# A change to a kernel

A Trainium2 kernel in raw Bass. Each change is traced through the code before it is run; then its result is given, and at the end why.

## The inputs

From the reference program:

~~~python
D_MODEL = 2048
BATCH = 1
SEQ = 256
DEPTH = 1
CTX_LEN = 256
GRID_W = 64
HEAD_DIM = 128
DA_HEADS = 8
DA_HALF = HEAD_DIM // 2
MLA_HEADS = 8
MLA_NOPE = 128
MLA_ROPE = 64
MLA_V = 128
Q_RANK = 384
KV_RANK = 256
ROPE_DIM = 64
ROPE_BASE = 10000.0
D_FF = 5632
CONV_W = 3
N_MOD = 6
EPS = 1e-6
Q_BLOCK = 128
DA_WIDTH = DA_HEADS * HEAD_DIM
MLA_WIDTH = MLA_HEADS * MLA_V
MIX_WIDTH = DA_WIDTH + MLA_WIDTH
MLA_QK = MLA_NOPE + MLA_ROPE
IN_WIDTH = 3 * DA_WIDTH + Q_RANK + KV_RANK + MLA_ROPE
DA_SCALE = 1.0 / math.sqrt(DA_HALF)
MLA_SCALE = 1.0 / math.sqrt(MLA_QK)
DEPTH_2 = 2
DN_QK_HEADS = 8
DN_V_HEADS = 16
DN_DK = 128
DN_DV = 128
DN_CONV = 4
DN_CHUNK = 64
SW_HEADS = 8
SW_PATTERNS = ((128, 1), (512, 4), (2048, 16))
SW_GROUPS = 3
SW_BLOCK = 128
ROPE_THETA = 500000.0
ROPE_DIM_2 = HEAD_DIM // 4
SC_WIDTH = 3072
SC_CONV = 3
A_Q = DN_QK_HEADS * DN_DK
A_K = DN_QK_HEADS * DN_DK
A_V = DN_V_HEADS * DN_DV
A_Z = A_V
B_Q = SW_GROUPS * SW_HEADS * HEAD_DIM
B_Z = B_V
def setup_inputs(seed=0):
    out = dict(first_inputs(seed))
    for name, value in second_inputs(seed + 1).items():
        if name != "x":
            out[name + "_2"] = value
    return out
def setup_inputs(seed=0):
    import zlib
    import numpy as np
    out = dict(_drawn_inputs(seed))
    spreads = {}
    factors = {'norm1_w': 4.827,
     'q_norm_w': 8.0,
     'kv_norm_w': 8.0,
     'lambda_q1': 4.41,
     'lambda_q2': 64.0,
     'lambda_k2': 3.883,
     'subln_w': 3.724,
     'conv_b': 8.0,
     'norm2_w': 4.902}
    for name, (base, spread) in spreads.items():
        noise = np.random.default_rng([zlib.crc32(name.encode()), seed]).standard_normal(out[name].shape)
        drawn = base * np.exp(spread * noise) if base else spread * noise
        out[name] = __import__('jax').numpy.asarray(drawn.astype(out[name].dtype))
    for name, factor in factors.items():
        out[name] = (out[name] * factor).astype(out[name].dtype)
    return out
~~~

## The kernel

This version passes the check below. Parts that the changes do not touch are left out, as marked.

~~~python
import math
from contextlib import ExitStack
import numpy as np
import concourse.bass as bass
from concourse import mybir
F32 = mybir.dt.float32
F32R = mybir.dt.float32r
ALU = mybir.AluOpType
ACT = mybir.ActivationFunctionType
AX = mybir.AxisListType.X
P = 128
SEQ = 256
TILES = SEQ // P
D = 2048
KT = D // P
CHUNK = 512
CT = CHUNK // P
GROUP = 4
RING = 4
EPS = 1e-6
HEADS = 8
HD = 128
HALF = HD // 2
DA_W = HEADS * HD
NOPE, ROPE, VD = 128, 64, 128
Q_RANK, KV_RANK = 384, 256
OFF_K, OFF_V, OFF_CQ = DA_W, 2 * DA_W, 3 * DA_W
# ... lines 28 to 32 left out
DA_SCALE = 1.0 / math.sqrt(HALF)
MLA_SCALE = 1.0 / math.sqrt(NOPE + ROPE)
# ... lines 35 to 38 left out
SW_GROUPS, SW_HEADS = 3, 8
# ... lines 40 to 44 left out
W_BQ = SW_GROUPS * SW_HEADS * HD
W_RAW = DN_V * DN_D + W_BQ + 3 * SW_HEADS * HD
SW_SCALE = HD ** -0.5
SC_W = 3072
SC_KT = SC_W // P
MASKED = -1.0e30
# ... lines 51 to 57 stand in the diff
ADA_ORDER = tuple(part * ADA_COLS + c for c in range(ADA_COLS) for part in (1, 0)) + tuple(
    part * ADA_COLS + c for part in (2, 3, 4, 5) for c in range(ADA_COLS))
N_ADA = 2 * ADA_COLS
HYBRID = (("conv0", 1), ("gates", 1), ("conv_a", 3), ("raw_a", 6), ("conv_b", 4), ("raw_b", 10))
# ... lines 62 to 67 left out
class Count:
    def __init__(self, engine, sem):
        self.engine, self.sem, self.n, self.loop_at = engine, sem, 0, None
    def begin(self, i, first, per_turn):
        self.loop_at = (i, first, per_turn, self.n)
    def end(self, last):
        i, first, per_turn, start = self.loop_at
# ... lines 75 to 77 left out
    def done(self, instruction):
        self.n += 1
        instruction.then_inc(self.sem, 1)
        if self.loop_at is None:
            self.engine.wait_ge(self.sem, self.n)
        else:
            i, first, per_turn, _ = self.loop_at
            self.engine.wait_ge(self.sem, (i - first) * per_turn + self.n)
class Layer:
    def __init__(self, w, chunks, groups, pieces, accs, k0=0, both=False):
        self.w, self.chunks, self.groups, self.k0, self.both = w, chunks, groups, k0, both
        self.p0, self.c0 = pieces, accs
# ... lines 90 to 94 left out
def build_program(nc, A, out):
    with ExitStack() as ctx:
        sems = {}
        def sem(name):
            if name not in sems:
                sems[name] = ctx.enter_context(nc.semaphore(name))
            return sems[name]
# ... lines 102 to 104 left out
        def place(name, shape, dt=F32, at=None):
            size = (int(np.prod(shape[1:])) * 4 + 31) // 32 * 32
            off = top[0] if at is None else at
            if at is None:
                top[0] += size
            assert off % 32 == 0 and off + size <= base + SBUF_BYTES, (name, off + size - base - SBUF_BYTES)
            return nc.alloc_sbuf_tensor_at(name, shape, dt, offset=off)
        def region(start, end):
            pos = [start]
# ... lines 114 to 123 left out
        a_hi = place("a_hi", [P, KT, SEQ], F32R)
        a_lo = place("a_lo", [P, KT, SEQ], F32R)
# ... lines 126 to 129 left out
        X = place("X", [P, TILES, D])
        S0 = top[0]
        stg = [place(f"stg{i}", [P, TILES, CHUNK]) for i in range(2)]
# ... lines 133 to 141 stand in the diff
        sel2 = place("sel2", [P, 2])
        sel4 = place("sel4", [P, CT, CT])
        ps = ctx.enter_context(nc.psum_tensor("ps", [P, 8, CHUNK], F32))
        pos = 0
        C = {}
        for name, n in PACKED_COLS:
# ... lines 148 to 151 left out
        sh1 = col[:, pos + 2 * KT:pos + 4 * KT].rearrange("p (k j) -> p k j", j=2)
        pos += 4 * KT
        for name in ("sh2", "s2", "m2"):
            C[name] = col[:, pos:pos + 16]
            pos += 16
        C["eps"] = col[:, pos:pos + 1]
# ... lines 158 to 163 stand in the diff
            nonlocal pieces, accs
            layers[name] = Layer(w, chunks, k_groups(n_k, n_groups), pieces, accs, k0, both)
            pieces, accs = layers[name].p1, layers[name].c1
        layer("wo", A["w_o"][0], 4, KT, 4)
        layer("up0", A["w_up"][0], 12, KT, 4)
        layer("down0", A["w_down"][0], 4, 24, 8, k0=0)
# ... lines 170 to 172 left out
        for name, chunks in HYBRID:
# ... lines 174 to 180 left out
        PROJ = dram("proj", (2 * SEQ, IN_W))
        PQ = dram("proj_q", (SEQ, HEADS * (NOPE + ROPE)))
        PKV = dram("proj_kv", (2 * SEQ, HEADS * (NOPE + VD)))
# ... lines 184 to 187 left out
        GROW = dram("gate_rows", (DN_V, SEQ))
        n_sys = DN_V * SEQ // DN_CHUNK
        AM = dram("delta_a", (DN_V, TILES, P, DN_CHUNK))
        QM = dram("delta_qk", (DN_V, TILES, P, DN_CHUNK))
        UM = dram("delta_u", (DN_V, TILES, P, DN_CHUNK))
        def load_piece(sp, L, p, kt, n_k, c_at, ncols=CHUNK, i=None, step=0):
# ... lines 194 to 200 left out
        def load_chunk(sp, L, n, c_at, ncols=CHUNK, i=None, step=0, skip=0):
# ... lines 202 to 204 left out
        def split_hi(act, L, n, g, ncols=CHUNK, i=None, step=0):
# ... lines 206 to 211 left out
        def split_lo(dve, L, n, g, ncols=CHUNK, i=None, step=0):
# ... lines 213 to 218 left out
        def split_chunk(split, eng, L, n, ncols=CHUNK, i=None, step=0, hooks={}, skip=0):
            for g in range(L.per):
                if g in hooks:
                    hooks[g]()
                if g >= skip:
                    split(eng, L, n, g, ncols, i, step)
            if "end" in hooks:
                hooks["end"]()
        def acc_pair(c):
            return 2 * (c % 2)
# ... lines 229 to 231 left out
        def matmul_chunk(pe, L, n, c, acts, ncols=CHUNK, i=None, step=0, cstep=0, hooks={}):
# ... lines 233 to 253 left out
        def chunk_done(eng, L, n, i=None, step=0):
            eng.wait_ge(sem("piece_used"), at(L.p0 + (n + 1) * L.per, i, step))
        def tile_of(buf, first=0):
# ... lines 257 to 261 left out
        LATE_ORDER = tuple(part * ADA_COLS + c for part in (3, 4, 2) for c in range(ADA_COLS))
# ... lines 263 to 271 left out
        BH, BL = B0 + KT * SEQ * 4, B0 + (MIX_KT + KT) * SEQ * 4
# ... lines 273 to 334 left out
        def ada_out(dve, chain, M):
            part, c = divmod(ADA_ORDER[M], ADA_COLS)
# ... lines 337 to 344 left out
                chain.done(nc.vector.scalar_tensor_tensor(m1[:, kt, :], scol[:], 1.0, pair(C["norm1_w"]), ALU.add, ALU.mult))
# ... lines 346 to 354 left out
        def z_flip(pe, j):
# ... lines 356 to 360 left out
            for k in range(2):
                c = slice((kt + k) * P, (kt + k + 1) * P)
                for t in range(TILES):
                    src, right = (ctx_in[t][:, c], diag_c[:, t, :]) if of_ctx else (X[:, t, c], diag[:, t, :])
# ... lines 365 to 382 left out
        def h_low(dve, j):
            hi, lo = h_split(j)
            dve.wait_ge(sem("flip_hi"), j + 1)
            nc.vector.tensor_tensor(lo, tmp_f(j), hi.bitcast(F32), ALU.subtract).then_inc(sem("flip_lo"), 1)
# ... lines 387 to 435 left out
                        proj_hi(act, 2)
        def ada_dve(dve, chain):
# ... lines 438 to 443 stand in the diff
                for j in range(first, last):
                    h_form(dve, j)
# ... lines 446 to 471 left out
            ada_out(dve, chain, 6)
            ada_copy(dve, 7)
# ... lines 474 to 480 stand in the diff
        def flips_before(name):
            return sum(list(FLIPS.values())[:list(FLIPS).index(name)])
        def wait_rms(eng, name):
            eng.wait_ge(sem("norm_rms"), NORMS.index(name) + 1)
        def wait_diag(eng, name):
# ... lines 486 to 491 stand in the diff
                                     ).then_inc(sem("norm_ss"), 1)
                act.wait_ge(sem("norm_ss"), TILES * NORMS.index(name) + t + 1)
            nc.scalar.activation(stat[:, s_at:s_at + len(srcs)], stat[:, s_at:s_at + len(srcs)], ACT.Sqrt,
                                 bias=C["eps"], scale=1.0 / n_ch).then_inc(sem("norm_rms"), 1)
        sq = place("sq_scratch", [P, D], at=S0)
        def sq_scratch(n):
            return sq[:, 0:n]
        def norm_diag_dve(dve, name, n, s_at, chain, diag=diag):
# ... lines 500 to 512 left out
        def flip_pe(pe, name, src, n_pairs, right, first_wait):
# ... lines 514 to 516 left out
        def flip_hooks(pe, L, name, src, right, first_wait, ready=None):
            n_pairs = FLIPS[name]
# ... lines 519 to 528 left out
            def before(g):
                if g == 0:
                    first_wait()
# ... lines 532 to 544 stand in the diff
                for k in range(2):
                    kt = 2 * j + k
                    f = tmp_f(j)[:, k, :]
                    src = ps[:, 4 + j % 2, k * SEQ:(k + 1) * SEQ]
                    if shift is None:
                        last = nc.vector.tensor_scalar(f, src, scale(kt), None, ALU.mult)
                    else:
                        last = nc.vector.tensor_scalar(f, src, scale(kt), shift(kt), ALU.mult, ALU.add)
                last.then_inc(sem("flip_f"), 1)
                if j >= 1:
                    low(j - 1)
            low(n_pairs - 1)
        def flip_act(act, name, n_pairs, hi):
            for j in range(n_pairs):
                act.wait_ge(sem("flip_f"), flips_before(name) + j + 1)
                nc.scalar.activation(hi[:, 2 * j:2 * j + 2, :], tmp_f(j), ACT.Copy).then_inc(sem("flip_hi"), 1)
        def tmp_f(j):
            return tmp[:, j % 2, :].rearrange("p (k s) -> p k s", k=2)
        def c_of(name, first=0):
            return lambda kt: C[name][:, first + kt:first + kt + 1]
# ... lines 565 to 567 left out
        CHUNKS = (
# ... lines 569 to 594 left out
        def piece(p):
            j, g = PIECES[p]
            kind, w, c0, ncols, both, _ = CHUNKS[j]
            kt, n_k = GROUPS[kind][g]
            return w[kt * P:(kt + n_k) * P, c0:c0 + ncols].rearrange("(k p) n -> p k n", p=P), n_k, ncols
        def proj_load(sp, p):
            src, n_k, ncols = piece(p)
# ... lines 602 to 633 left out
        def gate_bias_load(sp, which):
            part = (2, 5)[which]
            sp.dma_start(gate_bias[which][0:CT, :], A["b_ada"][0, part * D:(part + 1) * D].rearrange("(r n) -> r n", n=CHUNK)
                         ).then_inc(sem("gate_b_in"), 16)
        def proj_hi(act, p):
            _, n_k, ncols = piece(p)
# ... lines 640 to 649 left out
        def proj_lo(dve, p):
            _, n_k, ncols = piece(p)
# ... lines 652 to 663 left out
        def store_act(act, j):
            kind, _, c0, w, both, dst = CHUNKS[j]
# ... lines 666 to 688 left out
        def store_dve(dve, j):
            kind, _, _, w, both, _ = CHUNKS[j]
# ... lines 691 to 709 left out
            nc.scalar.activation(cols, cols, ACT.Sqrt, bias=C["eps"], scale=1.0 / n).then_inc(sem("lat_rms"), 1)
# ... lines 711 to 734 left out
        def lat_evict(dve, ms):
            for k, m in enumerate(ms):
                _, name, r = lat_source(m, 0)
# ... lines 738 to 775 left out
        def late_total(pe, M):
            pe.wait_ge(sem("late_used"), UNITS * (M + 1))
            part, c = divmod(LATE_ORDER[M], ADA_COLS)
# ... lines 779 to 786 left out
        def late_out(dve, chain, M):
            part, c = divmod(LATE_ORDER[M], ADA_COLS)
# ... lines 789 to 800 left out
                chain.done(nc.vector.scalar_tensor_tensor(C["m2"], C["s2"], 1.0, C["norm2_w"], ALU.add, ALU.mult))
# ... lines 802 to 827 left out
        def tile_list(tiles, first, k0=0):
# ... lines 829 to 898 left out
        WO = layers["wo"]
# ... lines 900 to 905 left out
        def att_load_qk(eng, h, i=None):
# ... lines 907 to 920 left out
        def att_load_v(sp, h, i=None):
# ... lines 922 to 1007 left out
        def rotate(chain, name, parts, i=None):
# ... lines 1009 to 1026 left out
        def att_rope(pool, chain, h, i=None):
# ... lines 1028 to 1089 left out
        def att_wt(pe, u, i=None):
# ... lines 1091 to 1094 left out
            src = ex[u % 2][:, 0, :] if latent else wt[u % 2][:]
# ... lines 1096 to 1115 left out
        def over_heads(eng, emit, chain=None, per=0):
# ... lines 1117 to 1161 left out
        def att_exp(act, u, i=None):
# ... lines 1163 to 1167 left out
            for j in range(1 if latent else 2):
                last = nc.scalar.activation(ex[par][:, j, :], ps[:, bank(u // 2, par) if latent else 2 * par + j, :], ACT.Exp,
                                            bias=mx[par][:, 2 + j:3 + j], scale=MLA_SCALE if latent else DA_SCALE,
                                            accum_out=mx[par][:, 4 + j:5 + j])
# ... lines 1172 to 1200 left out
            nc.scalar.activation(ssum[:], ssum[:], ACT.Sqrt, bias=C["eps"], scale=1.0 / HD).then_inc(sem("act_once"), 1)
        def att_max(dve, chain, u, i=None):
# ... lines 1203 to 1210 left out
        def att_weights(dve, chain, u, i=None):
# ... lines 1212 to 1239 left out
        def lambda_dve(dve, chain):
            dve.wait_ge(sem("lam_in"), 16 * 4)
            chain.done(nc.vector.tensor_tensor(lam_in[:, 0:4:2, :], lam_in[:, 0:4:2, :], lam_in[:, 1:4:2, :], ALU.mult))
            nc.vector.reduce_sum(lamt[:, 2:4], lam_in[:, 0:4:2, :], AX).then_inc(sem("at_dve"), 1)
# ... lines 1244 to 1285 left out
                nc.vector.tensor_scalar(C["subln_w"], C["subln_w"], 1.0 - LAMBDA_INIT, None, ALU.mult
                                        ).then_inc(sem("at_dve"), 1)
                dve.wait_ge(sem("at_dve"), 4)
        gate = [place(f"gate{i}", [P, CHUNK], at=S0 + i * CHUNK * 4) for i in range(2)]
        gated = tmp
        def gate_load(sp, m, which, n):
            if m >= 2:
                sp.wait_ge(sem("res_mul"), m - 1)
# ... lines 1294 to 1300 stand in the diff
            g = gate[m % 2][:].unsqueeze(1).to_broadcast([P, TILES, CHUNK])
# ... lines 1302 to 1314 stand in the diff
            sp.wait_ge(sem("at_dve"), 3)
            for n in range(4):
                gate_load(sp, n, 0, n)
                for g, (kt, n_k) in enumerate(WO.groups if n else ()):
                    load_piece(sp, WO, WO.p0 + n * WO.per + g, kt, n_k, n * CHUNK)
                    if g % 2:
                        g2_load(sp, G2_ATT + 2 * n + g // 2)
        def wo_pe(pe, hooks):
# ... lines 1323 to 1334 stand in the diff
                    for a in range(first, first + count):
                        g2_add(dve, G2_ATT + 2 * n + a // ADA_COLS, a % ADA_COLS)
                hooks = {1: lambda: adds(0), 2: lambda: adds(2), 3: lambda: (residual(dve, chain, WO, n - 1, n - 1), adds(4)),
                         "end": lambda: adds(6)} if n else {"end": lambda: adds(0, 8)}
                split_chunk(split_lo, dve, WO, n, hooks=hooks, skip=3 if n == 0 else 0)
        UP = [layers["up0"], layers["up1"]]
        DOWN = [layers["down0"], layers["down1"]]
        for L in UP:
# ... lines 1343 to 1353 left out
        def up_copy(act, q, n, i=None):
# ... lines 1355 to 1362 left out
            nc.scalar.activation(stg[n % 2][:], ps[:, acc_pair(c):acc_pair(c) + 2, :], ACT.Copy
                                 ).then_inc(sem(f"acc_free{c % 2}"), 1)
        def up_flip(pe, q, n, i=None):
            c = UP[q].c0 + n
            done = ff_pair(q, n // 2)
            pe.wait_ge(sem(f"acc_free{c % 2}"), at(c // 2 + 1, i, 1))
# ... lines 1369 to 1375 left out
        def up_conv(dve, chain, q, j, i=None):
# ... lines 1377 to 1384 left out
            src = [ps[:, 4 + k // 2, (k % 2) * SEQ:(k % 2 + 1) * SEQ] for k in range(CT)]
# ... lines 1386 to 1416 left out
        def up_pe(pe, q, hooks={}):
# ... lines 1418 to 1424 left out
        def up_act(act, q, skip, first_hook=None):
# ... lines 1426 to 1434 left out
        def up_dve(dve, chain, q, skip, first_hooks={}):
# ... lines 1436 to 1444 left out
        def down_pe(pe, q):
# ... lines 1446 to 1451 left out
            first = next(g for g, (kt, n) in enumerate(L.groups) if kt + n > last * CT)
            pe.wait_ge(sem("ff_lo"), ff_pair(q, last))
            for n in range(4):
                matmul_chunk(pe, L, n, L.c0 + n, [mix], hooks={first: own_inputs} if n == 0 else {})
        def down_act(act, q):
            L, U = DOWN[q], UP[q]
# ... lines 1458 to 1472 stand in the diff
                load_chunk(sp, L, n, n * CHUNK)
                if n == 0:
                    sp.wait_ge(sem("ff_flip0"), ff_pair(q, UP[q].chunks // 2 - 1) + 1)
                    sp.wait_ge(sem("ff_flip1"), ff_pair(q, UP[q].chunks // 2 - 1) + 1)
                gate_load(sp, 4 + 4 * q + n, 1, n)
        final_w = place("final_w_sb", [P, D], at=B0)
        def final_sp(sp):
# ... lines 1480 to 1493 stand in the diff
        HYB_NAMES = [name for name, chunks in HYBRID for n in range(chunks)]
        S_GT = HYB_NAMES.index("gates")
        CONV_AT = [s for s, name in enumerate(HYB_NAMES) if name.startswith("conv")]
        RAW_AT = [s for s, name in enumerate(HYB_NAMES) if name.startswith("raw")]
# ... lines 1498 to 1514 left out
        def wait_stored(eng, s):
            for par in range(2):
                eng.wait_ge(sem(f"hy_stored{par}"), stored_by(par, s))
# ... lines 1518 to 1520 left out
        def acc_freed(s):
            return sem(f"acc_free{acc_of(s) % 2}"), acc_of(s) // 2 + 1
# ... lines 1523 to 1543 left out
        egl = put("egl", [P, 2 * TILES, NH])
        def hyb_load(sp, s, g):
            L, n = HYB[s]
# ... lines 1547 to 1552 stand in the diff
                    q = 4 * s + g
                    if q == 9:
# ... lines 1555 to 1565 left out
                    if q == Q_END - 20:
# ... lines 1567 to 1570 left out
                        sp.dma_start(sw_c[:], tok(A["const_sw_c"])).then_inc(sem("sw_tab"), 16)
                        sp.dma_start(sw_n[:], tok(A["const_sw_s"])).then_inc(sem("sw_tab"), 16)
# ... lines 1573 to 1579 left out
        def cv_copy(act, s):
# ... lines 1581 to 1583 left out
            freed, _ = acc_freed(s)
            a = acc_pair(acc_of(s))
            nc.scalar.activation(stg[s % 2][:], ps[:, a:a + 2, :], ACT.Copy).then_inc(freed, 1)
# ... lines 1587 to 1599 left out
        def causal_conv(dve, chain, weights, taps):
            src = [ps[:, 4 + k // 2, (k % 2) * SEQ:(k % 2 + 1) * SEQ] for k in range(CT)]
# ... lines 1602 to 1639 left out
        def qk_squares(act, s):
# ... lines 1641 to 1643 left out
            for t in range(TILES):
                for j in range(CT):
                    last = nc.scalar.activation(sq_qk[:, t, j, :], stg[s % 2][:, t, j * DN_D:(j + 1) * DN_D], ACT.Square,
                                                accum_out=r_qk[:, t, n * CT + j:n * CT + j + 1])
            last.then_inc(sem("qk_ss"), 1)
        def raw_store(act, s):
# ... lines 1650 to 1655 left out
            nc.scalar.activation(stg[s % 2][:], ps[:, a:a + 2, :], ACT.Silu if m in GATED else ACT.Copy).then_inc(freed, 1)
            act.wait_ge(freed, count)
            act.dma_start(tok(RAW[:, m * CHUNK:(m + 1) * CHUNK]), stg[s % 2][:]).then_inc(sem(f"hy_stored{s % 2}"), 16)
# ... lines 1659 to 1687 left out
        def hyb_act(act):
            for s, (L, n) in enumerate(HYB):
                for g in range(4):
                    hyb_act_at(act, s, g)
                    if s or g == 3:
                        split_hi(act, L, n, g, in_columns(s)[1])
        def hyb_dve_at(dve, chain, s, g, steps):
            q = 4 * s + g
            if g == 0 and s - 3 in CONV_AT:
                cv_out(dve, s - 3)
            if g == 3 and s - 2 in CONV_AT:
# ... lines 1699 to 1704 stand in the diff
                gates_dve_3(dve, chain)
            if q == 30:
# ... lines 1707 to 1713 left out
            if q == Q_END - 2:
                for _ in steps:
                    pass
                nc.vector.memset(stat[:, 20:21], 0.0).then_inc(sem("solved"), 1)
# ... lines 1718 to 1758 left out
        def gates_sp(sp):
            sp.wait_ge(sem("x3"), 1)
            sp.dma_start(a_log[:], A["dn_a_log_2"].to_broadcast([P, NH])).then_inc(sem("gates_in"), 16)
# ... lines 1762 to 1774 left out
            nc.scalar.activation(G["sp"][:], G["t0"][:], ACT.Ln, bias=1.0).then_inc(sem("g_act"), 1)
# ... lines 1776 to 1781 left out
            nc.scalar.activation(r_qk[:], r_qk[:], ACT.Sqrt, bias=C["eps"]).then_inc(sem("g_act"), 1)
# ... lines 1783 to 1811 left out
            chain.done(nc.vector.scalar_tensor_tensor(G["sp"][:], G["z"][:], 0.0, G["sp"][:], ALU.max, ALU.add))
# ... lines 1813 to 1843 left out
        def blk_load(sp, h):
# ... lines 1845 to 1851 left out
            for b in range(2):
                src = GROW[2 * h:2 * h + 2, :].rearrange("v (t b j) -> b v t j", t=TILES, b=2)[b:b + 1]
# ... lines 1854 to 1926 left out
        def solve_sp(sp):
            for par in range(2):
                sp.wait_ge(sem(f"blk_stored{par}"), 32 * 4)
            src = AM.rearrange("h t (b i) j -> (h t b) (i j)", b=2)
# ... lines 1931 to 2130 left out
        def sw_flip(pe, h, part):
# ... lines 2132 to 2134 left out
            for j in range(2):
                for t in range(TILES):
                    src = sq_in[par][:, t, 2 * part + j] if 2 * part + j < SW_GROUPS else sk_in[par][:, t]
# ... lines 2138 to 2169 left out
        def fill_pe(pe, fill):
            kind, h, part = fill
# ... lines 2172 to 2247 left out
        def fill_act(act, fill):
            kind, h, part = fill
# ... lines 2250 to 2265 left out
        def dl_out(act, s, c):
            h, n, t, b, _ = step_of(s, c)
# ... lines 2268 to 2270 left out
        def sw_exp(act, u):
            act.wait_ge(sem("sw_max"), u + 1)
            nc.scalar.activation(sw_s[u % 2][:], sw_s[u % 2][:], ACT.Exp, bias=smx[u % 2][:, 1:2], scale=SW_SCALE,
                                 accum_out=smx[u % 2][:, 2:3]).then_inc(sem("sw_exp"), 1)
# ... lines 2275 to 2301 left out
            nc.scalar.activation(ss_a[:], ss_a[:], ACT.Sqrt, bias=C["eps"], scale=1.0 / DN_D).then_inc(sem("act_once"), 1)
        def dl_value(dve, s, c):
            h, n, t, b, _ = step_of(s, c)
# ... lines 2305 to 2309 left out
        def dl_state(dve, s, c):
            h, n, t, b, _ = step_of(s, c)
# ... lines 2312 to 2332 left out
        def sw_weights(dve, chain, u):
# ... lines 2334 to 2337 left out
            nc.vector.tensor_tensor(s_[:, 0:SEQ], s_[:, 0:SEQ], s_[:, 2 * SEQ:3 * SEQ], ALU.add).then_inc(sem("sw_w"), 1)
# ... lines 2339 to 2352 left out
        def joint_dve(dve, chain):
            for s in range(SLOTS):
# ... lines 2355 to 2357 left out
                if s == 0:
                    dve.wait_ge(sem("piece_used"), HO.p0)
# ... lines 2360 to 2377 left out
            chain.done(nc.vector.reciprocal(ss_a[:], ss_a[:]))
            for k in range(PAIRS):
                v = o_all[:, :, k * CHUNK:(k + 1) * CHUNK].rearrange("p t (h d) -> p t h d", d=DN_D)
                nc.vector.tensor_tensor(v, v, ss_a[:, :, 4 * k:4 * k + 4].unsqueeze(3).to_broadcast([P, TILES, 4, DN_D]), ALU.mult
                                        ).then_inc(sem("out_dve"), 1)
# ... lines 2383 to 2391 stand in the diff
        def plain_pe(pe, L, skip_wait=None):
            for n in range(4):
                matmul_chunk(pe, L, n, L.c0 + n, [mix], hooks=skip_wait if n == 0 and skip_wait else {})
# ... lines 2395 to 2409 stand in the diff
            return ps[:, a:a + 2, :]
        def sc_freed(n):
            return sem(f"acc_free{(SI.c0 + n) % 2}")
# ... lines 2413 to 2419 left out
        def sc_c(act, i=None):
# ... lines 2421 to 2423 left out
            nc.scalar.activation(stg[0][:], sc_acc(0), ACT.Copy).then_inc(sc_freed(0), 1)
        def sc_u(dve, i=None):
            chunk_done(dve, SI, 1, i, SB)
            dve.wait_ge(sc_freed(0), at(SI.c0 // 2 + 1, i, 2))
            nc.vector.tensor_tensor(stg[0][:], stg[0][:], sc_acc(1), ALU.mult).then_inc(sc_freed(1), 1)
        def sc_b(act, i=None):
# ... lines 2430 to 2432 left out
            nc.scalar.activation(stg[1][:], sc_acc(2), ACT.Copy).then_inc(sc_freed(2), 1)
        def sc_z(act, i):
            act.wait_ge(sem("piece_used"), at(SI.p0, i, SB))
            nc.scalar.activation(tmp[:], sc_acc(3), ACT.Silu).then_inc(sc_freed(3), 1)
        def sc_bz(dve, i):
            dve.wait_ge(sc_freed(3), i * 2 + ((SI.c0 + 3) // 2 - 1))
            nc.vector.tensor_tensor(stg[1][:], stg[1][:], tmp[:], ALU.mult).then_inc(sem("sc_bz"), 1)
        def sc_flip(pe, i, first=False):
# ... lines 2441 to 2450 left out
        def sc_conv(dve, chain, i):
# ... lines 2452 to 2457 left out
        def sc_hi(act, i):
            act.wait_ge(sem("sc_mul"), i)
            nc.scalar.activation(b_hi[:, bass.ds(i * CT - CT, CT), :], ff, ACT.Copy).then_inc(sem("sc_hi"), 1)
        def sc_lo(dve, i):
            dve.wait_ge(sem("sc_hi"), i)
            nc.vector.tensor_tensor(b_lo[:, bass.ds(i * CT - CT, CT), :], ff, b_hi[:, bass.ds(i * CT - CT, CT), :].bitcast(F32),
                                    ALU.subtract).then_inc(sem("sc_lo"), 1)
        N_SC = SC_W // CHUNK
# ... lines 2466 to 2506 left out
        def sc_last_pe(pe):
            sc_flip(pe, N_SC)
            def own_inputs():
                pe.wait_ge(sem("sc_lo"), N_SC)
            pe.wait_ge(sem("sc_lo"), N_SC - 1)
# ... lines 2512 to 2516 left out
        def last_sp(sp):
            chunk_done(sp, SI, SI.chunks - 1)
            sp.dma_start(w_last[:], A["final_norm_w_2"].rearrange("(a n) -> a n", a=1).to_broadcast([P, D])
                         ).then_inc(sem("norm_w_in"), 16)
            for t in range(TILES):
                sp.wait_ge(sem("y_out"), t + 1)
                sp.dma_start(out[t * P:(t + 1) * P, :], y_out[:, t, :]).then_inc(sem("out_stored"), 16)
            sp.wait_ge(sem("out_stored"), 16 * TILES)
# ... lines 2525 to 2531 stand in the diff
        x_tiles = [X[:, t, :] for t in range(TILES)]
        x_at = lambda kt, t: X[:, t, kt * P:(kt + 1) * P]
        block = ctx.enter_context(nc.Block())
        @block.sync
        def _(sp):
            ada_sp(sp)
            proj_sp(sp)
            att_sp(sp)
            wo_sp(sp)
# ... lines 2541 to 2550 stand in the diff
            sc_sp(sp)
            plain_sp(sp, SO)
            last_sp(sp)
        @block.gpsimd
        def _(pool):
# ... lines 2556 to 2562 left out
        def _(act):
            ada_act(act)
            proj_act(act)
            att_act(act)
            presplit(split_hi, act, WO)
# ... lines 2568 to 2575 stand in the diff
            up_act(act, 0, 3)
# ... lines 2577 to 2600 stand in the diff
            ada_dve(dve, chain)
            proj_dve(dve, chain)
            att_dve(dve, chain)
# ... lines 2604 to 2633 stand in the diff
            ada_pe(pe)
            proj_pe(pe)
            att_pe(pe)
            wo_pe(pe, flip_hooks(pe, WO, "mix", lambda kt, t: o_all[:, t, kt * P:(kt + 1) * P], lambda t: ident[:],
                                 lambda: (pe.wait_ge(sem("at_dve"), 4), pe.wait_ge(sem("at_o"), 4 * HEADS))))
            up_pe(pe, 0, flip_hooks(pe, UP[0], "n2", x_at, lambda t: diag[:, t, :], lambda: wait_diag(pe, "n2")))
# ... lines 2640 to 2642 left out
            hyb_pe(pe, flip_hooks(pe, CV, "n3", x_at, lambda t: diag[:, t, :], lambda: wait_diag(pe, "n3")))
# ... lines 2644 to 2647 left out
            sc_pe(pe, flip_hooks(pe, SI, "n4", x_at, lambda t: diag[:, t, :], lambda: wait_diag(pe, "n4")))
# ... lines 2649 to 2702 left out
~~~

## The check

Each version is built for the chip and then run in the instruction-level simulator with its race detector on. The run must end, and the outputs must be finite and agree with the reference within bounds. A version can fail by a data race, a semaphore race, a deadlock, NaN or inf, wrong values, a read of memory that it has not written, or a refusal by the build. The simulator fills memory that was never written with NaN and refuses most reads of bytes that still belong to an earlier tile.

## Change 1, to the kernel above

~~~diff
--- before.py
+++ after.py
@@ -51,7 +51,7 @@
 FF_PARTS = ((0, 24), (24, 20))
 MIX_KT = 24
 SBUF_BYTES = 212800
-PACKED_COLS = (("norm1_w", 16), ("norm2_w", 16), ("norm_w_2", 32), ("q_norm_w", 3), ("kv_norm_w", 2), ("subln_w", 1),
+PACKED_COLS = (("norm1_w", 16), ("norm2_w", 16), ("norm_w_2", 32), ("final_w", 16), ("q_norm_w", 3), ("kv_norm_w", 2), ("subln_w", 1),
                ("dn_norm_w_2", 1), ("conv_b", FT), ("conv_w0", FT), ("conv_w1", FT), ("conv_w2", FT),
                ("b_sh1", 16), ("b_s1", 16), ("b_sh2", 16), ("b_s2", 16))
 ADA_COLS = D // CHUNK
@@ -133,9 +133,10 @@
         tmp = place("tmp", [P, 2, CHUNK])
         S1 = top[0]
         ident = place("ident_sb", [P, P])
-        NCOL = 311 + 64 + 16 * 3 + 4
+        NCOL = 311 + 16 + 64 + 16 * 3 + 5
         col = place("col", [P, NCOL])
         stat = place("stat", [P, 32])
+        part = place("part", [P, 16])
         D0 = top[0]
         diag = place("diag", [P, TILES, P])
         condf = place("condf", [P, KT, 2])
@@ -158,6 +159,7 @@
         C["zero"] = col[:, pos + 1:pos + 2]
         C["lam"] = col[:, pos + 2:pos + 3]
         sub02 = col[:, pos + 3:pos + 4]
+        C["eps2"] = col[:, pos + 4:pos + 5]
         layers = {}
         pieces, accs = N_PROJ, 0
         def layer(name, w, chunks, n_k, n_groups, k0=0, both=False):
@@ -438,6 +440,7 @@
             for b in (4, 5):
                 nc.vector.memset(ps[:, b, :], 0.0)
             nc.vector.memset(C["eps"], EPS)
+            nc.vector.memset(C["eps2"], EPS * EPS)
             nc.vector.memset(C["zero"], 0.0)
             nc.vector.memset(sub02, LAMBDA_INIT).then_inc(sem("consts"), 1)
             def forms(first, last):
@@ -474,7 +477,9 @@
             ada_out(dve, chain, 7)
             proj_lo(dve, 3)
             forms(12, KT)
-        NORMS = ("n1", "n1c", "n2", "fn", "n3", "n4", "ln")
+        NORMS = ("n1", "n1c", "n2", "n3", "fn", "n4", "ln")
+        SQUARES = {"n2": 8, "n3": 16, "n4": 8, "ln": 8}
+        X_PARTS = {"n2": 2, "n3": 7, "n4": 2, "ln": 2}
         DIAGS = ("n1", "n1c", "n2", "n3", "n4")
         FLIPS = {"h": KT, "lat": 7, "mix": KT // 2, "n2": KT // 2, "n3": KT // 2,
                  "mix2": MIX_KT // 2, "n4": KT // 2}
@@ -486,6 +491,35 @@
             eng.wait_ge(sem("norm_diag"), DIAGS.index(name) + 1)
         def wait_flipped(eng, name):
             eng.wait_ge(sem("flip_lo"), flips_before(name) + FLIPS[name])
+        def squares_until(name, k):
+            return TILES * 2 + sum(list(SQUARES.values())[:list(SQUARES).index(name)]) + k
+        def x_part_until(name, k):
+            return sum(list(X_PARTS.values())[:list(X_PARTS).index(name)]) + k
+        def square_part(act, name, src, n, t, k, group=0):
+            if k >= TILES:
+                act.wait_ge(sem("norm_ss"), squares_until(name, k - TILES + 1))
+            c = 8 * group + 4 * t + n
+            nc.scalar.activation(ps[:, 6 + t, :], src, ACT.Square, accum_out=part[:, c:c + 1]).then_inc(sem("norm_ss"), 1)
+        def x_cols(n, t):
+            return X[:, t, n * CHUNK:(n + 1) * CHUNK]
+        def x_squares(act, name, L, n):
+            c = L.c0 + n
+            for t in range(TILES):
+                if n == 3 and t == 0:
+                    act.wait_ge(sem("x_part"), x_part_until(name, 1))
+                else:
+                    act.wait_ge(sem(f"acc_free{c % 2}"), c // 2 + 1)
+                square_part(act, name, x_cols(n, t), n, t, 2 * n + t)
+        def sum_parts(dve, name, s_at, squares, group=0):
+            dve.wait_ge(sem("norm_ss"), squares_until(name, squares))
+            nc.vector.reduce_sum(stat[:, s_at:s_at + TILES], part[:, 8 * group:8 * group + 8].rearrange("p (t n) -> p t n", t=TILES),
+                                 AX).then_inc(sem("x_part"), 1)
+        def root_act(act, name, k, s_at):
+            act.wait_ge(sem("x_part"), x_part_until("n3" if name == "fn" else name, k))
+            nc.scalar.activation(stat[:, s_at:s_at + TILES], stat[:, s_at:s_at + TILES], ACT.Sqrt, bias=C["eps2" if name == "n3" else "eps"],
+                                 scale=1.0 / D).then_inc(sem("norm_rms"), 1)
+        def root_table(act, i):
+            nc.scalar.activation(stat[:, 28 + i:29 + i], C["eps"], ACT.Sqrt)
         def norm_stats_act(act, name, srcs, n_ch, s_at):
             for t, src in enumerate(srcs):
                 nc.scalar.activation(sq_scratch(n_ch), src, ACT.Square, accum_out=stat[:, s_at + t:s_at + t + 1]
@@ -532,13 +566,15 @@
                 until(n_pairs if g >= RING - 1 else pairs_for(g + 1))
                 pe.wait_ge(sem("flip_lo"), flips_before(name) + pairs_for(g))
             return {g: (lambda g=g: before(g)) for g in range(L.per)}
-        def flip_dve(dve, name, n_pairs, scale, shift, hi, lo):
+        def flip_dve(dve, name, n_pairs, scale, shift, hi, lo, hooks={}):
             m = flips_before(name)
             def low(j):
                 dve.wait_ge(sem("flip_hi"), m + j + 1)
                 nc.vector.tensor_tensor(lo[:, 2 * j:2 * j + 2, :], tmp_f(j), hi[:, 2 * j:2 * j + 2, :].bitcast(F32),
                                         ALU.subtract).then_inc(sem("flip_lo"), 1)
             for j in range(n_pairs):
+                if j in hooks:
+                    hooks[j]()
                 dve.wait_ge(sem("flip_t"), m + j + 1)
                 if j >= 2:
                     dve.wait_ge(sem("flip_lo"), m + j - 1)
@@ -1294,7 +1330,7 @@
             sp.wait_ge(sem("mod_stored"), 16 * (which + 1))
             sp.dma_start(gate[m % 2][:], MOD[which, n:n + 1, :].to_broadcast([P, CHUNK])
                          ).then_inc(sem(f"gate_in{m % 2}"), 16)
-        def residual(dve, chain, L, n, m):
+        def residual(dve, chain, L, n, m, by_tile=False, scaled=False):
             c = L.c0 + n
             chunk_done(dve, L, n)
             dve.wait_ge(sem(f"gate_in{m % 2}"), 16 * (m // 2 + 1))
@@ -1302,13 +1338,55 @@
             nc.vector.tensor_tensor(gated[:], ps[:, acc_pair(c):acc_pair(c) + 2, :], g, ALU.mult
                                     ).then_inc(sem("res_mul"), 1)
             dve.wait_ge(sem("res_mul"), m + 1)
+            if by_tile:
+                for t in range(TILES):
+                    last = nc.vector.tensor_tensor(x_cols(n, t), x_cols(n, t), gated[:, t], ALU.add)
+                    if t == 1:
+                        last.then_inc(sem(f"acc_free{c % 2}"), 1)
+                        if scaled:
+                            dve.wait_ge(sem(f"acc_free{c % 2}"), c // 2 + 1)
+                    elif scaled:
+                        chain.done(last)
+                    else:
+                        last.then_inc(sem("x_part"), 1)
+                    if scaled:
+                        scale_part(dve, n, slice(t, t + 1))
+                return
             cols = slice(n * CHUNK, (n + 1) * CHUNK)
             nc.vector.tensor_tensor(X[:, :, cols], X[:, :, cols], gated[:], ALU.add
                                     ).then_inc(sem(f"acc_free{c % 2}"), 1)
-        def x_ready(eng, L):
-            c = L.c0 + L.chunks
-            for k in (c - 2, c - 1):
-                eng.wait_ge(sem(f"acc_free{k % 2}"), k // 2 + 1)
+            if scaled:
+                dve.wait_ge(sem(f"acc_free{c % 2}"), c // 2 + 1)
+                scale_part(dve, n, slice(0, TILES))
+        fw_g = [place(f"fw_g{i}", [P, D // 2], at=b + 4 * SEQ * 4) for i, b in enumerate((BH, BL))]
+        xg = stg[1]
+        def scale_sp(sp):
+            chunk_done(sp, DOWN[0], 3)
+            for i in range(2):
+                sp.dma_start(fw_g[i][:], A["final_w"][i * (D // 2):(i + 1) * (D // 2)].rearrange("(a n) -> a n", a=1
+                             ).to_broadcast([P, D // 2])).then_inc(sem("norm_w_in"), 16)
+        def scale_act(act):
+            act.wait_ge(sem("norm_w_in"), 32)
+            for i in range(2):
+                nc.scalar.activation(fw_g[i][:], fw_g[i][:], ACT.Square).then_inc(sem("fw_g"), 1)
+            act.wait_ge(sem("fw_g"), 2)
+            for i in range(2):
+                nc.scalar.activation(fw_g[i][:], fw_g[i][:], ACT.Sqrt, bias=C["eps"]).then_inc(sem("fw_g"), 1)
+        def scale_part(dve, n, tiles):
+            dve.wait_ge(sem("fw_g"), 4)
+            if n:
+                dve.wait_ge(sem("norm_ss"), squares_until("n3", 4 * (n - 1) + 2))
+            w = fw_g[n // 2][:, n % 2 * CHUNK:(n % 2 + 1) * CHUNK].unsqueeze(1).to_broadcast([P, tiles.stop - tiles.start, CHUNK])
+            nc.vector.tensor_tensor(xg[:, tiles], X[:, tiles, n * CHUNK:(n + 1) * CHUNK], w, ALU.mult).then_inc(sem("x_part"), 1)
+        def scaled_squares(act, n):
+            for t in range(TILES):
+                act.wait_ge(sem("x_part"), x_part_until("n3", n + 1 + (t if n == 3 else 0)))
+                square_part(act, "n3", xg[:, t, :], n, t, 4 * n + t)
+        def plain_squares(act, n):
+            c = DOWN[1].c0 + n
+            act.wait_ge(sem(f"acc_free{c % 2}"), c // 2 + 1)
+            for t in range(TILES):
+                square_part(act, "n3", x_cols(n, t), n, t, 4 * n + TILES + t, 1)
         mix = (tile_of(b_hi), tile_of(b_lo))
         hx = (tile_of(a_hi), tile_of(a_lo))
         def wo_sp(sp):
@@ -1323,12 +1401,14 @@
             for n in range(4):
                 matmul_chunk(pe, WO, n, WO.c0 + n, [mix], hooks=hooks if n == 0 else {})
             g2_total(pe)
-        def presplit(split, eng, L, n=3, w=CHUNK):
-            for g in range(n):
+        def presplit(split, eng, L, first=0, n=3, w=CHUNK):
+            for g in range(first, n):
                 split(eng, L, 0, g, w)
         def wo_act(act):
             for n in range(4):
-                split_chunk(split_hi, act, WO, n, skip=3 if n == 0 else 0)
+                split_chunk(split_hi, act, WO, n, skip=3 if n == 0 else 0,
+                            hooks={"end": lambda: x_squares(act, "n2", WO, n - 1)} if n else {})
+            root_table(act, 0)
         def wo_dve(dve, chain):
             for n in range(4):
                 def adds(first, count=2):
@@ -1458,15 +1538,18 @@
             last = U.chunks // 2 - 1
             split_chunk(split_hi, act, L, 0, hooks={
                 3: lambda: (up_copy(act, q, U.chunks - 1), up_silu(act, q, last)), 4: lambda: up_hi(act, q, last)})
+            if q == 1:
+                scale_act(act)
             for n in range(1, 4):
-                split_chunk(split_hi, act, L, n)
+                split_chunk(split_hi, act, L, n, hooks={
+                    5: lambda: (scaled_squares(act, n - 1), plain_squares(act, n - 1))} if q == 1 else {})
         def down_dve(dve, chain, q):
             L, U = DOWN[q], UP[q]
             last = U.chunks // 2 - 1
             split_chunk(split_lo, dve, L, 0, hooks={
                 3: lambda: (up_conv(dve, chain, q, last), up_mul(dve, q, last)), 4: lambda: up_lo(dve, q, last)})
             for n in range(1, 4):
-                split_chunk(split_lo, dve, L, n, hooks={3: lambda: residual(dve, chain, L, n - 1, 4 + 4 * q + n - 1)})
+                split_chunk(split_lo, dve, L, n, hooks={3: lambda: residual(dve, chain, L, n - 1, 4 + 4 * q + n - 1, scaled=q == 1)})
         def down_sp(sp, q):
             L = DOWN[q]
             for n in range(4):
@@ -1480,14 +1563,15 @@
             chunk_done(sp, DOWN[1], 3)
             sp.dma_start(final_w[:], A["final_w"].rearrange("(a n) -> a n", a=1).to_broadcast([P, D])
                          ).then_inc(sem("norm_w_in"), 16)
-        def final_dve(dve, chain):
-            wait_rms(dve, "fn")
-            chain.done(nc.vector.reciprocal(stat[:, 12:14], stat[:, 12:14]))
-            dve.wait_ge(sem("norm_w_in"), 16)
-            for t in range(TILES):
-                last = nc.vector.scalar_tensor_tensor(X[:, t, :], X[:, t, :], stat[:, 12 + t:13 + t], final_w[:],
-                                                      ALU.mult, ALU.mult)
-            last.then_inc(sem("x3"), 1)
+        def final_dve(dve, chain, t):
+            if t == 0:
+                wait_rms(dve, "fn")
+                chain.done(nc.vector.reciprocal(stat[:, 12:14], stat[:, 12:14]))
+                dve.wait_ge(sem("norm_w_in"), 48)
+            last = nc.vector.scalar_tensor_tensor(X[:, t, :], X[:, t, :], stat[:, 12 + t:13 + t], final_w[:],
+                                                  ALU.mult, ALU.mult)
+            if t == 1:
+                last.then_inc(sem("x3"), 1)
         CV, GT, HO = (layers[n] for n in ("conv0", "gates", "hout"))
         SI, SO = layers["scin"], layers["scout"]
         HYB = [(layers[name], n) for name, chunks in HYBRID for n in range(chunks)]
@@ -1547,6 +1631,7 @@
             c_at, ncols = in_columns(s)
             load_piece(sp, L, L.p0 + n * L.per + g, *L.groups[g], c_at, ncols)
         def hyb_sp(sp):
+            sp.wait_ge(sem("x_part"), x_part_until("n3", 5))
             sp.dma_start(dn_w[:], A["dn_conv_w_2"][0].rearrange("(k p) j -> p k j", p=P)).then_inc(sem("conv_w_in"), 16)
             for s in range(1, N_HYB):
                 for g in range(4):
@@ -1699,6 +1784,8 @@
                 if s == 2:
                     dve.wait_ge(sem("conv_w_in"), 32)
                 cv_conv(dve, chain, s - 2)
+            if q in (4, 5):
+                final_dve(dve, chain, q - 4)
             if q == 13:
                 gates_dve_1(dve)
             if q == 15:
@@ -2383,9 +2470,14 @@
         def mix2_ready(pe, j):
             if j < DN_V // 2 and j % (CT // 2) == 0:
                 pe.wait_ge(sem("out_dve"), PAIRS + j // (CT // 2) + 1)
-        def plain_residual(dve, L, n):
+        def plain_residual(dve, L, n, by_tile=False):
             c = L.c0 + n
             chunk_done(dve, L, n)
+            if by_tile:
+                for t in range(TILES):
+                    last = nc.vector.tensor_tensor(x_cols(n, t), x_cols(n, t), ps[:, acc_pair(c) + t, :], ALU.add)
+                    last.then_inc(sem(f"acc_free{c % 2}" if t else "x_part"), 1)
+                return
             cols = slice(n * CHUNK, (n + 1) * CHUNK)
             nc.vector.tensor_tensor(X[:, :, cols], X[:, :, cols], ps[:, acc_pair(c):acc_pair(c) + 2, :], ALU.add
                                     ).then_inc(sem(f"acc_free{c % 2}"), 1)
@@ -2395,15 +2487,17 @@
         def plain_sp(sp, L, skip=0):
             for n in range(4):
                 load_chunk(sp, L, n, n * CHUNK, skip=skip if n == 0 else 0)
-        def plain_act(act, L, skip, hooks={}):
+        def plain_act(act, L, skip, norm, hooks={}):
             for n in range(4):
-                split_chunk(split_hi, act, L, n, skip=skip if n == 0 else 0, hooks=hooks if n == 0 else {})
+                split_chunk(split_hi, act, L, n, skip=skip if n == 0 else 0,
+                            hooks={5: lambda: x_squares(act, norm, L, n - 1)} if n else hooks)
+            root_table(act, 1 if norm == "n4" else 2)
         def plain_dve(dve, L, skip, hooks={}):
             for n in range(4):
                 split_chunk(split_lo, dve, L, n, skip=skip if n == 0 else 0,
                             hooks={3: lambda: plain_residual(dve, L, n - 1)} if n else hooks)
-            plain_residual(dve, L, 3)
-        sc_w = place("sc_conv", [P, SC_KT, 3])
+        conv_at = sum(n for name, n in PACKED_COLS[:[name for name, _ in PACKED_COLS].index("conv_b")])
+        sc_w = col[:, conv_at:conv_at + SC_KT * 3].rearrange("p (k j) -> p k j", j=3)
         SB = 4 * SI.per
         def sc_acc(n):
             a = acc_pair(SI.c0 + n)
@@ -2525,7 +2619,7 @@
         def last_dve(dve, chain):
             wait_rms(dve, "ln")
             chain.done(nc.vector.reciprocal(stat[:, 18:20], stat[:, 18:20]))
-            dve.wait_ge(sem("norm_w_in"), 32)
+            dve.wait_ge(sem("norm_w_in"), 64)
             for t in range(TILES):
                 nc.vector.scalar_tensor_tensor(y_out[:, t, :], X[:, t, :], stat[:, 18 + t:19 + t], w_last[:],
                                                ALU.mult, ALU.mult).then_inc(sem("y_out"), 1)
@@ -2541,10 +2635,11 @@
             up_load(sp, 0)
             down_sp(sp, 0)
             up_load(sp, 1)
+            scale_sp(sp)
             down_sp(sp, 1)
             load_chunk(sp, CV, 0, 0)
             final_sp(sp)
-            sp.dma_start(sc_w[:], A["sc_conv_w_2"][0].rearrange("(k p) j -> p k j", p=P)).then_inc(sem("conv_w_in"), 16)
+            sp.dma_start(sc_w, A["sc_conv_w_2"][0].rearrange("(k p) j -> p k j", p=P)).then_inc(sem("conv_w_in"), 16)
             hyb_sp(sp)
             joint_sp(sp)
             plain_sp(sp, HO, RING)
@@ -2568,8 +2663,8 @@
             flip_act(act, "mix", KT // 2, b_hi)
             wo_act(act)
             presplit(split_hi, act, UP[0])
-            x_ready(act, WO)
-            norm_stats_act(act, "n2", [X[:, t, :] for t in range(TILES)], D, 10)
+            x_squares(act, "n2", WO, 3)
+            root_act(act, "n2", 2, 10)
             late_store(act, 1)
             flip_act(act, "n2", KT // 2, a_hi)
             act.wait_ge(sem("mod_stored"), 32)
@@ -2577,24 +2672,24 @@
             down_act(act, 0)
             up_act(act, 1, 0)
             down_act(act, 1)
-            x_ready(act, DOWN[1])
-            norm_stats_act(act, "fn", x_tiles, D, 12)
             presplit(split_hi, act, CV)
-            act.wait_ge(sem("x3"), 1)
-            norm_stats_act(act, "n3", x_tiles, D, 14)
+            scaled_squares(act, 3)
+            root_act(act, "n3", 6, 14)
+            plain_squares(act, 3)
             flip_act(act, "n3", KT // 2, a_hi)
+            root_act(act, "fn", 7, 12)
             hyb_act(act)
             joint_act(act)
             flip_act(act, "mix2", MIX_KT // 2, b_hi)
-            plain_act(act, HO, 3)
+            plain_act(act, HO, 3, "n4")
             presplit(split_hi, act, SI)
-            x_ready(act, HO)
-            norm_stats_act(act, "n4", x_tiles, D, 16)
+            x_squares(act, "n4", HO, 3)
+            root_act(act, "n4", 2, 16)
             flip_act(act, "n4", KT // 2, a_hi)
             sc_act(act)
-            plain_act(act, SO, 0, {3: lambda: sc_z(act, N_SC), 4: lambda: sc_hi(act, N_SC)})
-            x_ready(act, SO)
-            norm_stats_act(act, "ln", x_tiles, D, 18)
+            plain_act(act, SO, 0, "ln", {3: lambda: sc_z(act, N_SC), 4: lambda: sc_hi(act, N_SC)})
+            x_squares(act, "ln", SO, 3)
+            root_act(act, "ln", 2, 18)
         @block.vector
         def _(dve):
             chain = Count(dve, sem("dve_chain"))
@@ -2604,30 +2699,37 @@
             presplit(split_lo, dve, WO)
             flip_dve(dve, "mix", KT // 2, lambda kt: C["subln_w"] if kt < HEADS else 1.0, None, b_hi, b_lo)
             wo_dve(dve, chain)
-            residual(dve, chain, WO, 3, 3)
-            presplit(split_lo, dve, UP[0])
+            presplit(split_lo, dve, UP[0], 0, 2)
+            residual(dve, chain, WO, 3, 3, by_tile=True)
             dve.wait_ge(sem("msum"), N_ADA + N_LATE + 1)
             gate_out(dve, 1, 5)
+            sum_parts(dve, "n2", 10, 8)
             norm_diag_dve(dve, "n2", TILES, 10, chain)
-            flip_dve(dve, "n2", KT // 2, c_of("m2"), c_of("sh2"), a_hi, a_lo)
+            flip_dve(dve, "n2", KT // 2, c_of("m2"), c_of("sh2"), a_hi, a_lo, {4: lambda: presplit(split_lo, dve, UP[0], 2)})
             up_dve(dve, chain, 0, 3)
             down_dve(dve, chain, 0)
             up_dve(dve, chain, 1, 0, first_hooks={3: lambda: residual(dve, chain, DOWN[0], 3, 7)})
+            chain.done(nc.vector.tensor_tensor(C["norm_w_2"][:, 0:KT], C["norm_w_2"][:, 0:KT], C["final_w"], ALU.mult))
             down_dve(dve, chain, 1)
-            residual(dve, chain, DOWN[1], 3, 11)
-            final_dve(dve, chain)
-            presplit(split_lo, dve, CV)
+            presplit(split_lo, dve, CV, 0, 2)
+            residual(dve, chain, DOWN[1], 3, 11, by_tile=True, scaled=True)
+            sum_parts(dve, "n3", 14, 14)
             norm_diag_dve(dve, "n3", TILES, 14, chain)
-            flip_dve(dve, "n3", KT // 2, c_of("norm_w_2"), None, a_hi, a_lo)
+            flip_dve(dve, "n3", KT // 2, c_of("norm_w_2"), None, a_hi, a_lo, {
+                4: lambda: (presplit(split_lo, dve, CV, 2), sum_parts(dve, "n3", 12, 16, 1))})
             hyb_dve(dve, chain)
             joint_dve(dve, chain)
             flip_dve(dve, "mix2", MIX_KT // 2, lambda kt: C["dn_norm_w_2"] if kt < DN_V else 1.0, None, b_hi, b_lo)
             plain_dve(dve, HO, 3)
-            presplit(split_lo, dve, SI)
+            presplit(split_lo, dve, SI, 0, 2)
+            plain_residual(dve, HO, 3, by_tile=True)
+            sum_parts(dve, "n4", 16, 8)
             norm_diag_dve(dve, "n4", TILES, 16, chain)
-            flip_dve(dve, "n4", KT // 2, c_of("norm_w_2", 16), None, a_hi, a_lo)
+            flip_dve(dve, "n4", KT // 2, c_of("norm_w_2", 16), None, a_hi, a_lo, {4: lambda: presplit(split_lo, dve, SI, 2)})
             sc_dve(dve, chain)
             plain_dve(dve, SO, 0, {3: lambda: (sc_bz(dve, N_SC), sc_conv(dve, chain, N_SC)), 4: lambda: sc_lo(dve, N_SC)})
+            plain_residual(dve, SO, 3, by_tile=True)
+            sum_parts(dve, "ln", 18, 8)
             last_dve(dve, chain)
         @block.tensor
         def _(pe):
~~~

### Trace

1. The hunks, in order.
 - `PACKED_COLS` gains `final_w` (16); `NCOL` grows; `part` [P,16] is new; `C["eps2"]` sits at `pos+4` with a memset.
 - `NORMS` is reordered; `SQUARES` and `X_PARTS` are new, with helpers on `norm_ss`, `x_part`, `norm_rms` and PSUM banks 6 and 7.
 - `flip_dve` gains hooks. `residual` gains `by_tile` and `scaled`, and `x_ready` goes.
 - `fw_g` lies over tiles of b_hi and b_lo; `xg = stg[1]`; `scale_*` and the square helpers are new.
 - `presplit` takes `first`. `wo_act`, `down_act` and `plain_act` get hooks, and the residual in `down_dve` gets `scaled`.
 - `final_dve` is split by tile and moved to q 4 and 5; `hyb_sp` waits on `x_part`.
 - `sc_w` moves into `col`; `norm_w_in` targets become 48 and 64; the engine bodies are reordered.

2. Columns. The packed names sum to 16+16+32+16+3+2+1+1 = 87, then 4·44 = 176, then 64, so 327 = 311+16. Adding 64, 48 and 5 gives 444, and `eps2` is the last column. `col` grows from 1728 to 1792 bytes after rounding, `part` adds 64, and `sc_conv` (288 bytes) goes, so the net is down. The code that fills the packed columns is left out; it carries `final_w` only if it walks `PACKED_COLS`.

3. `sc_w` over `conv_b`. It covers columns 87 to 158, meaning conv_b and part of conv_w0. Could the DMA overwrite them before the last `up_conv`? Its issue follows `final_sp`, which waits `chunk_done(sp, DOWN[1], 3)`. PE reaches that only after `ff_lo` of the last pair, which follows the last `up_conv` on DVE. Ordered.

4. `norm_ss`. n1 and n1c leave 4 = `TILES * 2`. For n2, k = 2n+t runs 0..7. Square k waits for 4+k-1, meaning square k-2, the previous writer of the same bank, has completed. For n3, the scaled squares are 4n+t and the plain ones 4n+2+t. The middle trip n=1 gives 4,5,6,7, and the last gives 12,13, then 14,15 after the root. `sum_parts(... 14, 14)` covers all eight scaled columns of group 0 (4t+n), and the later one waits for 16. The columns do not collide.

5. `x_part`. n2: the residual's tile 0, then the sum, is 2. n3: chunks 0..2 give 3, chunk 3's tiles give 4 and 5, the sums give 6 and 7. `scaled_squares(3)` waits for 4 and 5, and the roots for 6 and 7. n4 and ln take 2 each. In the scaled tile path tile 0 uses `chain.done`, so it adds no extra increment. All increments come from DVE. `norm_rms` order n2, n3, fn, n4, ln matches the new `NORMS`.

6. Reuse of `part`. The next norm's square overwrites columns that DVE sums. ACT passes `root_act` first, which waits for the sum's `x_part`; for fn that is 7, before `hyb_act`. Closed.

7. `fw_g`. BH and BL are b_hi and b_lo tile 16, and adding `4 * SEQ * 4` gives tile 20. Each is 4096 bytes, tiles 20..23. DOWN[1] uses 20 tiles (0..19), and DOWN[0], which used 24, is finished by `chunk_done(sp, DOWN[0], 3)`. `final_w` takes B0..B0+8191, which is disjoint. The `dn_w` load, whose address is unprinted, now waits for the fifth n3 increment, after the last read of `fw_g`.

8. `norm_w_in`. Two loads give 32, and ACT waits for 32. Could the third DMA mix in? It waits for DOWN[1] chunk 3, whose hi splits follow `scale_act` on ACT. So it cannot. The later targets 48 and 64 agree.

9. `xg` is stg[1]. The gates occupy S0..S0+4095, which is stg[0]. UP[1]'s last copy uses stg[1], and PE has flipped it before `chunk_done(DOWN[1], 0)`, which the first `scale_part` follows. For n = 1, 2, 3 DVE waits for 4(n-1)+2 squares, exactly the scaled squares of chunk n-1. The second tile of chunk 3 is disjoint from the first.

10. The mathematics. Let m = mean(X²). The weight becomes sqrt(fw²+eps), so the sum gives mean(X²fw²) + eps·m, and the bias adds eps². The true norm of X·fw/sqrt(m+eps) has mean(X²fw²) + eps(m+eps). These are equal. `norm_w_2[:, 0:KT]` is multiplied by `final_w` under `chain.done` before its flip, so signs are kept. The values stand.

11. The delayed `final_dve`. It rewrites X after `flip_dve` has seen every `flip_t` (PE reads of X) and after `norm_ss` 16 (ACT reads). Does something overwrite `final_w` at B0 first? ACT no longer waits on `x3`. Before q=5 DVE has not split piece 5, so PE can have finished only chunk 0 (pieces 0..3), whose copy goes to stg[0]. `cv_conv` comes first at q=11, and `gates_sp` still waits on `x3`. The printed lines close it.

12. Deadlock in the down chunks. At chunk 3, ACT at hook 5 waits for `x_part` 3, from DVE's hook 3 residual of chunk 2. That residual needs PE's chunk 2 and squares of chunk 1 from ACT's previous hook. No cycle. At the tail, ACT presplits CV before `scaled_squares(3)`, and DVE takes lo pieces 0 and 1 before the residual, so both proceed. In `flip_dve`, piece 2 is split at j=4, before `flip_t` of that pair is required; PE needs it only at g=2.

13. Hook 5 fires only if `L.per` exceeds 5. HO and SO have 24 k tiles; down0 uses 8 groups. The group count of down1 is left out; with 5 groups the squares of chunks 0..2 would never run and `sum_parts` would hang. Nothing printed gives 5, since down0's 8 is finer than four tiles a piece requires.

14. Banks 6 and 7. ACT writes scratch squares there. Accumulators are 0..3 and the flips that `flip_dve` reads are 4 and 5. The Trainium skill's PSUM page says any two of TensorE, ScalarE and VectorE on one bank and quadrant at once collide, even at different columns. During `wo`, what does `g2_total(pe)` write while `x_squares(WO, 2)` or `(WO, 3)` runs? Its body is left out. `gate_out(dve, 1, 5)` passes 5, which may be the bank or the part index, so the printed lines do not settle it. Attention's use precedes `piece_used` of WO chunk 0, and joint's precedes HO. For n3, n4 and ln, PE writes only 0..5 in printed lines.

15. Legality and write order. A 4-byte ScalarE write into one PSUM bank is allowed by the same page. `root_table` writes stat 28..30, each once; whether omitted code holds values there is not shown. By-tile residuals let ACT read tile 0 while DVE writes tile 1, which are disjoint. `acc_free` is raised once, after both tiles have been read from PSUM.

16. Weighing. No printed line yields a fault. The counts, buffer lifetimes, the algebra and the wait graph all close. The riskiest new access is the scratch write to banks 6 and 7 beside `g2_total`. Next is the reuse of tiles 20..23 by `fw_g`, closed by `chunk_done(sp, DOWN[0], 3)`, and then the late read of `final_w`, closed by the piece order at q=5. The forecast is a pass, with doubt left for the omitted bank and the group count.

Verdict before the run: it passes the check (chance of passing: 75 in 100).

### Result

The version passed the check. It also gave the right result on a Trainium2 chip.

## Why change 1 passed

A near version failed with a data race:

~~~text
RaceCondition: Single-core race (core 0)
READ(fw_g1_147) without proper synchronization with prior op WRITE(dn_conv_183) that updates conv_w_in to 32, but this READ only waited on conv_w_in >= 0. The prior op is SDMA packets on HWDGE queue of SP (qSPDynamicHW) engines 0,1,2,3,4,5,6,7,8,9,10,11,12,13,14,15 (#411 on engine 0).
Prior Instruction I-1072 :  SP DMACopy out=[dt.float32@dn_conv_183_set:[[128, 128], [4, 32], [1, 4]]] in=[dt.float32@in_dn_conv_w_2_set:[[4, 128], [512, 32], [1, 4]]] queue=qSPDynamicHW mode=Copy oob_is_err=True cce_op=AluOpType.bypass single_packet=False ant_dge_precooked=True  update:S[conv_w_in]+=16
[cut]
~~~

From that version to this one:

~~~diff
--- before.py
+++ after.py
@@ -1632,4 +1632,5 @@
             load_piece(sp, L, L.p0 + n * L.per + g, *L.groups[g], c_at, ncols)
         def hyb_sp(sp):
+            sp.wait_ge(sem("x_part"), x_part_until("n3", 5))
             sp.dma_start(dn_w[:], A["dn_conv_w_2"][0].rearrange("(k p) j -> p k j", p=P)).then_inc(sem("conv_w_in"), 16)
             for s in range(1, N_HYB):
~~~

The tightest place is the reuse of SBUF under `fw_g`. SP runs `final_sp` and then `hyb_sp`; the last PE-related wait printed before the `dn_w` load is `chunk_done(sp, DOWN[1], 3)`. That wait shows that PE has used the pieces, not that DVE has done its last residual. The last residual, `residual(dve, chain, DOWN[1], 3, 11, by_tile=True, scaled=True)`, runs on DVE after the same event and reads `fw_g[1]` in `scale_part`.

The near version lacked only `sp.wait_ge(sem("x_part"), x_part_until("n3", 5))`. Its message names `READ(fw_g1_147)` against `WRITE(dn_conv_183)`, an SP DMA, so the two overlap in SBUF although the address of `dn_w` is left out. The reading instruction is not named; likely it is the chunk 3 multiply.

With the line, SP waits for 2 + 5 = 7 on `x_part`. The n3 increments are one each for chunks 0, 1 and 2, then one for each tile of chunk 3, so the fifth marks the completed last read. The rule comes from the message: a DMA write must be ordered after the earlier readers of its bytes. The semaphore of PE's progress does not order DVE work that comes after it.

The trace in hindsight. The forecast was right. Step 7 decided it: the `dn_w` load "now waits for the fifth n3 increment, after the last read of `fw_g`".

Step 13 is false in "`sum_parts` would hang": without those squares DVE would stop earlier, in `scale_part` at n = 1, which waits for 2 squares of n3.

Step 11's "The printed lines close it" is too strong, since buffer addresses and several `hyb_sp` loads are left out.

Step 16 credits `fw_g` to `chunk_done(sp, DOWN[0], 3)`, which guards only its filling; the `x_part` wait guards its end.

Steps 12, 13 and 14 leaned on left-out lines. The result shows that down1 has more than 5 groups, without giving the exact count, and shows no collision in banks 6 and 7 in the runs made.

To carry over. When a scratch buffer is read in a residual after the last matmul, check that the next DMA into those bytes waits for something that follows that read, such as the reading engine's own semaphore, not only on PE's `piece_used`.
